# Two-layer hybrid mixer with selected attention, convolution, gating and merged branches

A Trainium2 kernel in Tile, and a series of changes to it. Each change is traced through the code, then its result is given.

The kernel streams weight chunks from DRAM into the `raw` ring and splits each into a high and a low float32r half in the `wh` and `wl` rings. `mm3` forms each product as three matmuls that accumulate in one PSUM bank. After a start phase that follows the string `START`, each layer is a row of calls of `step`: a step issues one group of matmuls on the tensor engine, while generators in `front`, `back` and `idle` issue vector, scalar and GpSimd work and give way at `HOP`, `PE` and `STEP`. Intermediate tiles of up to 2 KiB per partition share the 26 slots of the tag `t`, and some tables go through DRAM tiles such as `itabs`. The framework tracks the accesses to every tile and adds the waits, so the order in which the code issues accesses decides which of two dependent ones waits for the other.

## The inputs

The reference program's inputs, by name, type and shape:

~~~text
x: float32 [1, 512, 1024]
p: float32 [2, 1, 512, 256]
positions: int32 [1, 512]
g_pre: float32 [2, 1024]
w_in: float32 [2, 1024, 8100]
conv_w: float32 [2, 3, 256]
conv_b: float32 [2, 256]
ln_g: float32 [2, 256]
ln_b: float32 [2, 256]
w_spatial: float32 [2, 4, 128, 128]
b_spatial: float32 [2, 4, 128]
b_merge: float32 [2, 4096]
w_branch: float32 [2, 4, 256, 1024]
w_out: float32 [2, 1024, 1024]
g_post: float32 [2, 1024]
w_ple: float32 [2, 256, 1024]
w_ple_gate: float32 [2, 1024, 1024]
~~~

## The kernel

This version passes the check below. Parts that the changes do not touch are left out, as marked.

~~~python
import math
from contextlib import ExitStack
import numpy as np
import concourse.bass as bass
import concourse.tile as tile
from concourse import mybir
from concourse._compat import with_exitstack
from concourse.masks import make_identity
F32 = mybir.dt.float32
F32R = mybir.dt.float32r
BF16 = mybir.dt.bfloat16
I32 = mybir.dt.int32
AF = mybir.ActivationFunctionType
ALU = mybir.AluOpType
L = 2
S = 512
D = 1024
P = 128
NT = S // P
KT = D // P
W = 256
PLE = 256
EPS = 1e-6
IDX_SCALE = (4 * 32) ** -0.5
TOPK = 128
ROUNDS = TOPK // 8
QK_SCALE = 64 ** -0.5
MASKED = -3.0e38
TAKEN = -3.4028234663852886e38
BETWEEN = -3.2e38
FAR = -1.0e30
OFF = {}
_o = 0
for _n, _w in (("aq", 256), ("ak", 256), ("av", 256), ("iq", 128), ("ik", 32), ("iw", 4),
               ("bb", 256), ("bc", 256), ("bx", 256), ("cq", 256), ("ck", 256), ("cv", 256),
               ("du", 256), ("dv", 256), ("gate", 1024), ("merge", 4096)):
    OFF[_n] = (_o, _w)
    _o += _w
def _span(name, i=0, n=None):
    o, w = OFF[name]
    n = w if n is None else n
    return list(range(o + i, o + i + n))
TGROUPS = {
    "T1": _span("cv") + _span("ik") + _span("iw"),
    "T2": _span("av") + _span("dv"),
}
CCOLS = {(n, c): _span(n, P * c, P) for n in ("aq", "ak", "cq", "ck", "bb", "bc", "bx", "du") for c in range(2)}
CCOLS["iq", 0] = _span("iq")
CCOLS.update({(f"gate{n}", c): _span("gate", W * n + P * c, P) for n in range(4) for c in range(2)})
MERGES = (1, 3, 2, 0)
PAIRED = ("T1", "T2", "Y0", "Y1", "G0")
def tiles_of(cols):
    return 4 if cols <= 256 else 2
def chunk_plan():
    plan, step = [], 0
    for l in range(L):
# ... lines 57 to 59 left out
        def tgroup(name, cols, steps):
            nonlocal step
            n = tiles_of(cols)
            for c in range(KT // n):
                first, last = step, step + steps - 1
                if name in PAIRED and (l, name) != (0, "T1"):
                    first, last = step + c // 2, step + c // 2 + 2
                here.append(("t", n * cols, (name, c), first, last))
            step += steps
        def ccols(*names):
            nonlocal step
            for a in names:
                here.append(("c", KT * P, a, step, step))
                step += 1
        def both(n):
            return [(n, 0), (n, 1)]
        tgroup("T1", 292, 4)
        ccols(*both("cq"), *both("ck"), ("iq", 0), *both("aq"), *both("ak"))
        for c in range(2):
            ccols(("bc", c), ("bx", c), ("bb", c))
        ccols(*both("du"))
        tgroup("T2", 512, 4)
        for n in MERGES:
            ccols(*both(f"gate{n}"))
        for n in MERGES:
            for h in range(2):
                here.append(("w", 1024, (n, h), step, step + 3))
                ccols(*((f"merge{n}", dt) for dt in range(4 * h, 4 * h + 4)))
        for h in range(2):
            tgroup(f"Y{h}", 512, 4)
        here.append(("p", 1024, (l, 0), step, step))
        step += 1
        for h in range(2):
# ... lines 93 to 95 left out
PLAN = chunk_plan()
def lay_weights(w_in, w_branch, w_out, w_ple, w_ple_gate):
    parts = []
    def rows_in(a):
        return a.reshape(-1, P, a.shape[1]).transpose(1, 0, 2).reshape(P, -1)
# ... lines 101 to 104 left out
                h = slice(512 * int(g[1]), 512 * int(g[1]) + 512) if g[0] in "YG" else None
                src = w_in[l][:, TGROUPS[g]] if h is None else (w_out if g[0] == "Y" else w_ple_gate)[l][:, h]
                r = P * tiles_of(src.shape[1])
                a = rows_in(src[r * c:r * c + r])
            elif kind == "c":
                g, c = arg
                cols = CCOLS[arg] if arg in CCOLS else _span("merge", D * int(g[5]) + P * c, P)
                a = rows_in(w_in[l][:, cols])
            elif kind == "w":
                a = rows_in(w_branch[l][arg[0]][:, 512 * arg[1]:512 * arg[1] + 512])
            else:
                a = rows_in(w_ple[arg[0]][:, 512 * arg[1]:512 * arg[1] + 512])
            assert a.shape == (P, n)
            parts.append(np.ascontiguousarray(a).reshape(-1))
    return np.concatenate(parts)
QB, TB, SB, RAWB, WB, LEAD = 10, 26, 24, 2, 6, 4
STICKD, MIX0, SELECT0, ATTEND0, RATES = 3, 3, 8, 5, (1, 2, 3, 2)
START = ("i Q f s0 r0 P00 P01 s1 h0 r1 p1 w P02 P03 E00 t0 h1 e0 E01 A10,11 s2 B10,11 t1 E02 r2 E10 w E03 h2 e1 P12 s3 "
         "E11 P13 m00 r3 w E12 t2 m10 e2 h3 E13 m01,11 t3 e3 w m20,21 m30,31 T0 T1 w m02,12,22,32 T2 m03,13,23,33")
WARM = 3
HOP, PE, STEP, SUMS, ROOT = "hop", "pe", "step", "sums", "root"
def split_steps(chunks):
    out = []
    for k, (_, _, _, first, _) in enumerate(chunks):
        free = chunks[k - WB][4] if k >= WB else -2
        s = max(first - LEAD, free + 1, out[-1][0] if out else -1)
        if [o[0] for o in out].count(s) >= 1:
            s += 1
        s = min(s, first - 1)
        late = free >= s or bool(out) and out[-1] == (s, True)
        assert free <= s and (not out or out[-1] <= (s, late))
        out.append((s, late))
    return out
@with_exitstack
def hybrid_kernel(ctx: ExitStack, tc: tile.TileContext, w, x, p_t, pos, inv_freq, rows, small, ws_t, b_sp, out):
    nc = tc.nc
    V, A, G = nc.vector, nc.scalar, nc.gpsimd
    consts = ctx.enter_context(tc.tile_pool(name="consts", bufs=1))
    stream = ctx.enter_context(tc.tile_pool(name="stream", bufs=1))
    qpool = ctx.enter_context(tc.tile_pool(name="qpool", bufs=QB))
    tpool = ctx.enter_context(tc.tile_pool(name="tpool", bufs=TB))
    spool = ctx.enter_context(tc.tile_pool(name="spool", bufs=SB))
    psum = ctx.enter_context(tc.tile_pool(name="psum", bufs=8, space=bass.MemoryType.PSUM))
    dram = ctx.enter_context(tc.tile_pool(name="dram", bufs=1, space=bass.MemoryType.DRAM))
    ctx.enter_context(tc.manual_schedule())
    def T(name, shape=(P, 512), dt=F32):
        return tpool.tile(list(shape), dt, tag="t", name=name)
    def Q(name, dt=F32R):
        return qpool.tile([P, 4, S], dt, tag="q", name=name)
    def halves_cm(name):
        q = Q(name)
        return q[:, 0:2], q[:, 2:4]
    def halves_tm(name):
        q = Q(name).rearrange("p (a k) (b f) -> p a (k b) f", a=2, b=2)
        return q[:, 0], q[:, 1]
    def stacked(name):
        return Q(name).rearrange("p t (n a f) -> p t n a f", n=4, a=2)
    def sm(name, n, dt=F32):
        return spool.tile([P, n], dt, tag="s", name=name)
    def bank(name):
        return psum.tile([P, 512], F32, tag="ps", name=name)
    def load(dst, src):
        nc.sync.dma_start(dst, src)
        return dst
# ... lines 169 to 171 left out
    raws, halves = {}, {}
    state = {"load": 0, "split": 0, "use": 0, "step": 0}
    def load_to(i):
        while state["load"] < min(i, len(chunks)):
            k = state["load"]
            n = chunks[k][1]
            raws[k] = stream.tile([P, 1024], F32, tag="raw", name=f"raw{k}", bufs=RAWB)
            for c in ((0, n // 2), (n // 2, n)) if k == 0 else ((0, n),):
                src = bass.AP(tensor=w.tensor, offset=w.offset + offs[k] + c[0], ap=[[n, P], [1, c[1] - c[0]]])
                load(raws[k][:, c[0]:c[1]], src)
            state["load"] += 1
    def split_chunk(k):
        n = chunks[k][1]
        h = stream.tile([P, 1024], F32R, tag="wh", name=f"wh{k}", bufs=WB)
        lo = stream.tile([P, 1024], F32R, tag="wl", name=f"wl{k}", bufs=WB)
# ... lines 187 to 189 left out
        for c in (slice(0, n // 2), slice(n // 2, n)) if k == 0 else (slice(0, n),):
# ... lines 191 to 193 left out
            if k == 0:
                yield HOP
        load_to(k + 1 + RAWB)
    def due(late):
        k = state["split"]
        while k < len(chunks) and when[k] == (state["step"], late):
            yield split_chunk(k)
            k += 1
            state["split"] = k
    def take(n=1):
        k = state["use"]
        state["use"] += n
        for c in chunks[k:k + n]:
            assert c[3] <= state["step"] + n
        return list(range(k, k + n))
    def mm3(ps, a, b, start, stop):
        (ah, al), (bh, bl) = a, b
        nc.tensor.matmul(ps, ah, bh, start=start, stop=False)
        nc.tensor.matmul(ps, ah, bl, start=False, stop=False)
        nc.tensor.matmul(ps, al, bh, start=False, stop=stop)
    ROWS = (slice(0, 64), slice(64, 128))
    def half_h(h, src, scale=None):
        if scale is None:
            A.copy(h, src)
        else:
            A.mul(h, src, scale)
    def half_l(h, lo, src, scale=None):
        if scale is None:
            V.tensor_tensor(lo, src, h.bitcast(F32), op=ALU.subtract)
        else:
            V.scalar_tensor_tensor(lo, src, scale, h.bitcast(F32), op0=ALU.mult, op1=ALU.subtract)
    def split(h, lo, src, scale=None):
        half_h(h, src, scale)
        yield HOP
        half_l(h, lo, src, scale)
    front, back, idle = [], [], []
    chained, weights_first = [False], [True]
    def rounds(live):
        waiting = []
        while live:
            for g in list(live):
# ... lines 235 to 240 left out
                elif r is None:
                    for q in (front, back, idle):
                        if g in q:
                            q.remove(g)
        return waiting
    def step(mm=None):
        splits = list(due(False)) if mm else []
        if chained[0]:
            waiting = rounds(list(front))
            waiting += rounds(splits + back)
        else:
            waiting = rounds(splits) if weights_first[0] else []
            waiting += rounds(front + ([] if weights_first[0] else splits) + back)
        waiting += rounds(list(idle))
        if mm:
# ... lines 256 to 259 left out
        if mm:
            state["step"] += 1
    def later(g, n):
        for _ in range(n):
            yield STEP
        yield from g
    def settle(gens):
        while any(g in q for g in gens for q in (front, back, idle)):
            step()
    xin = {}
    def load_x(t):
        for hf in range(2):
            if (t % 2, hf) == (0, 0):
                xin["q"] = Q(f"x{t}", F32)
            xin[t, hf] = load(xin["q"][:, t % 2 * 2 + hf], x[t * P:(t + 1) * P, hf * 512:(hf + 1) * 512])
    def row(l, o, name):
        t = spool.tile([P, D], F32, tag="row", name=name, bufs=1)
        return load(t, bass.AP(tensor=rows.tensor, offset=rows.offset + l * 2560 + o, ap=[[0, P], [1, D]]))
    line = spool.tile([1, D], F32, tag="row", name="line", bufs=1)
    load(line, bass.AP(tensor=rows.tensor, offset=rows.offset, ap=[[0, 1], [1, D]]))
    fline = load(consts.tile([1, 48], F32, name="fline"), bass.AP(tensor=inv_freq.tensor, offset=inv_freq.offset, ap=[[0, 1], [1, 48]]))
    lift = consts.tile([1, P], F32, name="lift")
    V.memset(lift, 1.0)
    A.preload_act_table_set("silu_and_others")
    gpre = [bank(f"gpre{k}") for k in range(2)]
    zero = consts.tile([P, 512], BF16, name="zero")
    V.memset(zero, 0.0)
    cold = bank("cold")
    def warm(n):
        for _ in range(n):
            nc.tensor.matmul(cold, zero[:, :P], zero, start=True, stop=True)
    warm(WARM)
    for k in range(2):
        nc.tensor.matmul(gpre[k], lift, line[:, 512 * k:512 * k + 512], start=True, stop=True)
    freq = consts.tile([P, 48], F32, name="freq")
    praw = {}
    def load_pt(l):
        praw[l] = [load(T("praw"), p_t[l, :, k]) for k in range(2)]
    praw[0] = [load(T("praw"), p_t[0, :, 0])]
    load_to(1)
    praw[0].append(load(T("praw"), p_t[0, :, 1]))
    load_x(0)
    load_x(1)
# ... lines 303 to 307 left out
    prms = [load(consts.tile([P, 40], F32, name=f"prm{l}"), small[l]) for l in range(L)]
    posi = consts.tile([P, NT], I32, name="posi")
    nc.gpsimd.dma_start(posi, pos)
    ident = consts.tile([P, P], F32, name="ident")
    make_identity(nc, ident)
    neg_half = consts.tile([P, 1], F32, name="neg_half")
    G.memset(neg_half, -0.5)
    cosc = consts.tile([P, S], F32, name="cosc")
    sinc = consts.tile([P, S], F32, name="sinc")
    cos32 = consts.tile([P, NT, 2, 16], F32, name="cos32")
    sin32 = consts.tile([P, NT, 2, 16], F32, name="sin32")
    bias0 = consts.tile([P, P], F32, name="bias0")
    UNITS = ([(3, 0)], [(2, 0), (0, 384)], [(1, 0)])
    WIDTH = (512, 512, 256)
    where = {t: (u, c0) for u, ts in enumerate(UNITS) for t, c0 in ts}
    far = [consts.tile([P, 512], F32, name=f"far{u}") for u in range(2)]
    far.append(far[0][:, 256:])
    def make_tables():
# ... lines 326 to 343 left out
        V.tensor_scalar(turn2, ang, -1.0, None, op0=ALU.mult)
        V.tensor_tensor(turn2, ang, turn2, op=ALU.max)
        V.tensor_scalar(turn2, turn2, -1.0, float(np.float32(math.pi / 2)), op0=ALU.mult, op1=ALU.add)
        yield SUMS
        sn = T("sn", (P, NT, 48))
        A.activation(sn, ang, AF.Sin)
        cs = T("cs", (P, NT, 48))
        A.activation(cs, turn2, AF.Sin)
        yield SUMS
        s = slice(32, 48)
        V.tensor_scalar(sin32[:, :, 0], sn[:, :, s], -1.0, None, op0=ALU.mult)
        V.tensor_copy(sin32[:, :, 1], sn[:, :, s])
        for hf in range(2):
            V.tensor_copy(cos32[:, :, hf], cs[:, :, s])
        yield SUMS
        for o, n in ((32, 16), (0, 32)):
            wide = [T(i, (P, NT, P // n, n)) for i in ("cwide", "swide")]
            for hf in range(0, P // n, 2):
                s = slice(o, o + n)
                for w, x in zip(wide, (cs, sn)):
                    V.tensor_copy(w[:, :, hf], x[:, :, s])
                V.tensor_copy(wide[0][:, :, hf + 1], cs[:, :, s])
                V.tensor_scalar(wide[1][:, :, hf + 1], sn[:, :, s], -1.0, None, op0=ALU.mult)
            yield PE
            turned = [turn_blocks("wtr", w.rearrange("p t a f -> p (t a f)")) for w in wide]
            yield STEP
            to = (T("cosi"), T("sini")) if o else (cosc, sinc)
            for k, (d, ps) in enumerate(zip(to, turned)):
                A.copy(d.rearrange("p (b s) -> p b s", b=4), ps)
                if o:
                    nc.gpsimd.dma_start(itabs[k * P:(k + 1) * P], d)
    def make_masks():
        G.memset(bias0, 0.0)
        G.affine_select(out=bias0, in_=bias0, pattern=[[-1, P]], compare_op=ALU.is_ge, fill=FAR, base=0, channel_multiplier=1)
        for u in range(2):
            G.memset(far[u], 0.0)
            for t, c0 in UNITS[u]:
                dg = far[u][:, c0 + t * P:c0 + (t + 1) * P]
                G.affine_select(out=dg, in_=dg, pattern=[[-1, P]], compare_op=ALU.is_gt, fill=FAR, base=0, channel_multiplier=1)
    def rstd(v, parts, n):
        if len(parts) > 1:
            V.tensor_tensor(v, parts[0], parts[1], op=ALU.add)
            V.tensor_scalar(v, v, 1.0 / n, EPS, op0=ALU.mult, op1=ALU.add)
        else:
            V.tensor_scalar(v, parts[0], 1.0 / n, EPS, op0=ALU.mult, op1=ALU.add)
        yield HOP
        G.tensor_tensor(v, v, neg_half[:, :1].to_broadcast(list(v.shape)), op=ALU.pow)
    def rstd2(v, ss):
        V.scalar_tensor_tensor(v, ss[:, 1:2], 1.0 / D, ss[:, 0:1], op0=ALU.mult, op1=ALU.add)
        yield HOP
        G.tensor_tensor(v, v, neg_half[:, :1].to_broadcast(list(v.shape)), op=ALU.pow)
    def turn_blocks(name, src):
        ps = bank(name)
        for b in range(4):
            nc.tensor.transpose(ps[:, b * P:(b + 1) * P], src[:, b * P:(b + 1) * P], ident)
        return ps.rearrange("p (b s) -> p b s", b=4)
    hT = {}
    def new_hT():
        for q in range(2):
            hT[q] = (Q(f"hh{q}"), Q(f"hl{q}"))
    def split_turned(xT, t, ps, hops=1):
        s = slice(t * P, (t + 1) * P)
        for hf in range(2):
            half_h(xT[hf][0][:, :, s], ps[hf])
        for _ in range(hops):
            yield HOP
        for hf in range(2):
            half_l(xT[hf][0][:, :, s], xT[hf][1][:, :, s], ps[hf])
    def heads(x):
        return x.rearrange("p (n f) -> p n f", n=4)
    def weigh(out, v, j, n, wh, wl, start, stop):
        lhs = v[:, j, n].rearrange("p a f -> p (a f)")
        nc.tensor.matmul(out, lhs, wh, start=start, stop=False)
        nc.tensor.matmul(out, lhs, wl, start=False, stop=stop)
    def square(ps, dst):
        A.activation(T("junk"), ps, AF.Square, accum_out=dst)
    def tmm(ps, lhs, ks, t, cols, n, kts=range(KT), cs=slice(0, 512)):
        for kt in kts:
            h, lo = halves[ks[kt // n]]
            s = slice(kt % n * cols + cs.start, kt % n * cols + min(cs.stop, cols))
            mm3(ps, lhs(kt, t), (h[:, s], lo[:, s]), kt == 0, kt == KT - 1)
    def tgroup(lhs, cols, use, apart=None, finish=None):
        n = tiles_of(cols)
        ks = take(KT // n)
        for t in range(0, NT, 2) if apart is not None else ():
            banks = [bank("tg") for _ in range(2)]
            for hf in range(2):
                def mm():
                    for i in range(2):
                        tmm(banks[i][:, :cols], lhs, ks, t + i, cols, n, range(4 * hf, 4 * hf + 4))
                step(mm)
            front.append(use(t, banks[0]))
            front.append(later(use(t + 1, banks[1]), apart))
        for t in range(NT) if apart is None else ():
            if finish and t == NT - 1:
# ... lines 439 to 445 left out
            front.append(use(t, ps))
    def ccol(use):
        k, = take()
        ps = bank("cc")
        step(lambda: cmm(ps, k))
        front.append(use(ps))
    def cmm(ps, k):
        h, lo = halves[k]
        for kt in range(KT):
            s = slice(kt * P, (kt + 1) * P)
            mm3(ps, (h[:, s], lo[:, s]), (hT[kt // 4][0][:, kt % 4], hT[kt // 4][1][:, kt % 4]), kt == 0, kt == KT - 1)
    def hlhs(kt, t):
        s = slice(t * P, (t + 1) * P)
        return hT[kt // 4][0][:, kt % 4, s], hT[kt // 4][1][:, kt % 4, s]
    xdram = dram.tile([S, D], F32, name="xdram")
    itabs = dram.tile([2 * P, S], F32, name="itabs")
    pdram = dram.tile([L * S, 512], F32, name="pdram")
    new_hT()
    def first(t):
# ... lines 465 to 471 left out
        r = sm("rs", 1)
        yield from rstd2(r, ss)
        yield ROOT
        for k in range(2):
# ... lines 476 to 478 left out
        yield STEP
        yield from split_turned(hT, t, ps)
    def run_to(g, what):
        for r in g:
            if r == what:
                break
    def split_next(n=1):
        for _ in range(n):
            for _ in split_chunk(state["split"]):
                pass
            state["split"] += 1
    banks = {}
    take(6)
    pts, pps = {}, {}
    def split_p(l, ks=(0, 1)):
        for k in ks:
            q = (T("ph", dt=F32R), T("pl", dt=F32R))
            pts.setdefault(l, []).append(q)
            for _ in split(q[0], q[1], praw[l][k]):
                pass
    def split_first():
        g = split_chunk(0)
        for k in range(2):
            split_p(0, (k,))
            next(g)
            next(g)
        for _ in g:
            pass
        state["split"] = 1
    def frequencies():
        ps = bank("freq")[:, :48]
        nc.tensor.matmul(ps, lift, fline, start=True, stop=True)
        V.tensor_copy(freq, ps)
    def ple_mm(ps, pts, k, t, ks=(0, 1)):
        h, lo = halves[k]
        s = slice(t * P, (t + 1) * P)
        for i in ks:
            cs = slice(512 * i, 512 * i + 512)
            mm3(ps, (pts[i][0][:, s], pts[i][1][:, s]), (h[:, cs], lo[:, cs]), i == 0, i == 1)
    def ple_out(l, t):
        o = T("ple")
        if l and t < 2:
            V.tensor_scalar(o, pps.pop((l, t)), 0.5, None, op0=ALU.mult)
        else:
            A.mul(o, pps.pop((l, t)), 0.5)
        nc.gpsimd.dma_start(pdram[l * S + t * P:l * S + (t + 1) * P, :], o)
    def some(*tcs):
        for t, c in tcs:
            h, lo = halves[2 + c]
            if t not in banks:
                banks[t] = bank("tg")
            for i in range(2):
                kt, s = 2 * c + i, slice(292 * i, 292 * i + 292)
                mm3(banks[t][:, :292], hlhs(kt, t), (h[:, s], lo[:, s]), kt == 0, kt == KT - 1)
    gs = [first(t) for t in range(NT)]
    tables = make_tables()
    for o in START.split():
        if o == "i":
            split_first()
# ... lines 538 to 545 left out
        elif o[0] == "T":
            run_to(tables, SUMS)
        elif o[0] == "p":
            split_p(int(o[1]))
# ... lines 550 to 554 left out
        elif o[0] in "AB":
            for i in o[1:].split(","):
                l, t = int(i[0]), int(i[1])
                h, lo = halves[l]
# ... lines 559 to 566 left out
                    else:
                        nc.tensor.matmul(pps[l, t], pts[l][k][0][:, s], lo[:, cs], start=False, stop=k == 1)
        elif o[0] == "E":
            ple_out(int(o[1]), int(o[2]))
        elif o[0] == "m":
            some(*((int(i[0]), int(i[1])) for i in o[1:].split(",")))
        else:
            run_to(gs[int(o[1])], {"s": SUMS, "r": ROOT, "h": PE, "t": STEP, "e": None}[o[0]])
    make_masks()
    for prm in prms:
        V.tensor_scalar(prm[:, 8:40], prm[:, 8:40], 0.5, None, op0=ALU.mult)
    while when[state["split"]][0] < 4:
        split_next()
    state["step"] = 4
    t1_banks = banks
    back.append(tables)
    for l in range(L):
        prm = prms[l]
        def conv_w(c, i):
            return prm[:, 3 * c + i:3 * c + i + 1]
        def conv_b(c):
            return prm[:, 6 + c:7 + c]
        def b_merge(n, dt):
            return prm[:, 8 + 8 * n + dt:9 + 8 * n + dt]
        qT, iqT, iws, bias, gates, raw, oT = {}, {}, {}, {}, {}, {}, {}
        def rope(dst, src, cs, sn, heads, t, name):
            half = cs.shape[-1]
            n = heads * 2 * half
            d3 = dst.rearrange("p (h f) -> p h f", h=heads)
            s3 = src.rearrange("p (h f) -> p h f", h=heads)
            c3 = cs[:, t].rearrange("p a f -> p (a f)")[:, None, :].to_broadcast([P, heads, 2 * half])
            V.tensor_tensor(d3, s3, c3, op=ALU.mult)
            tmp = T(name)[:, :n].rearrange("p (h f) -> p h f", h=heads)
            for a in range(2):
                s2 = sn[:, t, a][:, None, :].to_broadcast([P, heads, half])
                V.tensor_tensor(tmp[:, :, a * half:(a + 1) * half], s3[:, :, (1 - a) * half:(2 - a) * half], s2, op=ALU.mult)
            V.tensor_tensor(d3, d3, tmp, op=ALU.add)
        vc = stacked("vc")
        ikT = T("ikT", dt=F32R)
        def use_t1(t, ps):
            half_h(vc[:, t, :, 0], heads(ps[:, 0:256]))
            iw = sm("iw", 4)
            V.tensor_scalar(iw, ps[:, 288:292], IDX_SCALE, None, op0=ALU.mult)
            iws[t] = iw
            r = T("ir")
            rope(r[:, :32], ps[:, 256:288], cos32, sin32, 1, t, "ropei")
            yield HOP
            half_l(vc[:, t, :, 0], vc[:, t, :, 1], heads(ps[:, 0:256]))
            sk = T("isk")[:, :P].rearrange("p (a b f) -> p a b f", a=2, b=2)
            rk = r[:, :32]
            rk2 = rk[:, None, :].to_broadcast([P, 2, 32])
            for a in range(2):
                A.copy(sk[:, a, 0].bitcast(F32R), rk)
            yield HOP
            V.tensor_tensor(sk[:, :, 1], rk2, sk[:, :, 0], op=ALU.subtract)
            yield STEP
            yield PE
            tk = bank("iktr")
            nc.tensor.transpose(tk[:, :P], sk.rearrange("p a b f -> p (a b f)"), ident)
            yield STEP
            V.tensor_copy(ikT[:, t * P:(t + 1) * P], tk[:, :P])
        if l:
            tgroup(hlhs, 292, use_t1, 1)
        else:
            for t in range(NT):
                front.append(later(use_t1(t, t1_banks[t]), t // 2))
        chained[0] = False
        cq, ck = Q("cq"), Q("ck")
        cql = [T(f"cql{h}", dt=F32R) for h in range(4)]
        def use_cq(c, ps):
            for b in range(2):
                half_h(cq[ROWS[b], 2 * c + b], ps[ROWS[b]], QK_SCALE)
            yield HOP
            for b in range(2):
                half_l(cq[ROWS[b], 2 * c + b], cql[2 * c + b][ROWS[b]], ps[ROWS[b]], QK_SCALE)
            yield HOP
            for b in range(2):
                for x in (cq[:, 2 * c + b], cql[2 * c + b]):
                    nc.gpsimd.dma_start(x[ROWS[1 - b]], x[ROWS[b]])
        def use_ck(c, ps):
            for b in range(2):
                half_h(ck[ROWS[b], 2 * c + b], ps[ROWS[b]])
            yield HOP
            for b in range(2):
                half_l(ck[ROWS[b], 2 * c + b], ck[ROWS[1 - b], 2 * c + b], ps[ROWS[b]])
        for use in (use_cq, use_ck):
            for c in range(2):
                ccol(lambda ps, use=use, c=c: use(c, ps))
        def stick(c, b):
            rs, n = ROWS[b], 2 * c + b
            z = {}
            def zmm(u):
                ps = bank("cz")
                for t, c0 in UNITS[u]:
                    o, ts = ps[:, c0:c0 + (t + 1) * P], slice(t * P, (t + 1) * P)
                    nc.tensor.matmul(o, cq[:, n, ts], ck[:, n, :(t + 1) * P], start=True, stop=False)
                    nc.tensor.matmul(o, cql[n][:, ts], ck[:, n, :(t + 1) * P], start=False, stop=True)
                return ps
            def turn(*js):
                ps, at, o = bank("ctr"), {}, 0
                for j in js:
                    at[j] = o
                    for t in range(j, NT):
                        u, c0 = where[t]
                        nc.tensor.transpose(ps[:, o:o + P], z[u][:, c0 + j * P:c0 + (j + 1) * P], ident)
                        o += P
                return ps[:, :o], at
            def halves_of(turned):
                for ps, at in turned:
                    wt = (T("cwh", dt=F32R), T("cwl", dt=F32R))
                    wh, wl = [w[:, :ps.shape[-1]] for w in wt]
                    half_h(wh, ps)
                    parts.append((wh, wl, at))
                yield HOP
                for (ps, _), (wh, wl, _) in zip(turned, parts):
                    half_l(wh, wl, ps)
            def weights():
                for wh, wl, at in parts:
                    for j, o in at.items():
                        s = slice(o, o + S - j * P)
                        weigh(av[:, j * P:], vc, j, n, wh[:, s], wl[:, s], j == 0, j == NT - 1)
# ... lines 688 to 713 left out
            parts = []
            yield from halves_of(turned)
            yield PE
            turned = [turn(2, 3)]
# ... lines 718 to 722 left out
            parts = []
            yield from halves_of(turned)
            yield STEP
            yield PE
            weights()
            yield STEP
            if b == 0:
                raw[2, c] = T("oc")
            o = raw[2, c][rs]
            A.copy(o, av[64:])
            yield HOP
            V.tensor_tensor(o, av[:64], o, op=ALU.add)
        def start_stick():
            A.preload_act_table_set("natural_log_exp_and_others")
            yield STEP
        back.append(start_stick())
        sticks = [later(stick(c, b), STICKD * (2 * c + b)) for c in range(2) for b in range(2)]
        back.extend(sticks)
        weights_first[0] = False
        itab = [load(T(n), itabs[k * P:(k + 1) * P]) for k, n in enumerate(("cosi", "sini"))]
        def use_iq(ps):
            (r, x), y = itab, T("iy")
            V.tensor_tensor(x, ps, x, op=ALU.mult)
            V.tensor_tensor(r, ps, r, op=ALU.mult)
            yield HOP
            for i in range(8):
                nc.gpsimd.dma_start(y[16 * (i ^ 1):16 * (i ^ 1) + 16, P:], x[16 * i:16 * i + 16, P:])
            yield STEP
            V.tensor_tensor(r[:, P:], r[:, P:], y[:, P:], op=ALU.add)
            yield HOP
            q = (x.bitcast(F32R), y.bitcast(F32R))
            yield from split(q[0][:, P:], q[1][:, P:], r[:, P:])
            yield HOP
            for h in range(4):
                iqT[h] = T("iqT", dt=F32R)
                for a in range(4):
                    nc.gpsimd.dma_start(iqT[h][32 * a:32 * a + 32, P:], q[a // 2][32 * h:32 * h + 32, P:])
        ccol(use_iq)
        def use_a(ks, c, ps):
            r, x, y = T("ar"), T("ax"), T("ay")
            V.tensor_tensor(x, ps, sinc, op=ALU.mult)
            V.tensor_tensor(r, ps, cosc, op=ALU.mult)
            yield HOP
            for i in range(4):
                nc.gpsimd.dma_start(y[32 * (i ^ 1):32 * (i ^ 1) + 32], x[32 * i:32 * i + 32])
            yield STEP
            V.tensor_tensor(r, r, y, op=ALU.add)
            yield HOP
            if ks:
                for b in range(2):
                    half_h(kT[ROWS[b], 2 * c + b], r[ROWS[b]])
                yield HOP
                for b in range(2):
                    half_l(kT[ROWS[b], 2 * c + b], kTl[ROWS[b], 2 * c + b], r[ROWS[b]])
                yield HOP
                for b in range(2):
                    for x in (kT, kTl):
                        nc.gpsimd.dma_start(x[ROWS[1 - b], 2 * c + b], x[ROWS[b], 2 * c + b])
            else:
                for b in range(2):
                    qT[c, b] = T("qT", dt=F32R)
                    half_h(qT[c, b][ROWS[b]], r[ROWS[b]], QK_SCALE)
                yield HOP
                for b in range(2):
                    half_l(qT[c, b][ROWS[b]], qT[c, b][ROWS[1 - b]], r[ROWS[b]], QK_SCALE)
        kT, kTl = Q("kT"), Q("kTl")
        for ks in range(2):
            for c in range(2):
                ccol(lambda ps, ks=ks, c=c: use_a(ks, c, ps))
        rate = {"select": 0}
        def select():
            bias[0] = bias0
            for i in range(1, NT):
                n = (i + 1) * P
                cur = T("cur")
                for h in range(4):
                    if h % 2 == 0:
                        yield PE
                        ps = [bank("sc") for _ in range(2)]
                        for k in range(2):
                            nc.tensor.matmul(ps[k][:, :n], iqT[h + k][:, i * P:(i + 1) * P], ikT[:, :n], start=True, stop=True)
                        yield STEP
                    if h == 0:
                        V.tensor_scalar(cur[:, :n], ps[0][:, :n], 0.0, iws[i][:, 0:1], op0=ALU.max, op1=ALU.mult)
                    else:
# ... lines 808 to 828 left out
        def attend():
            units = [(m2, n) for m2 in range(2) for n in range(4)]
            N = len(units)
            lg, pr, tr, av, pt = {}, {}, {}, {}, {}
            oT[0] = halves_cm("oTa")
            def blocks(m2):
                return [(j, (0, 1) if j <= 2 * m2 else (1,), 256 * j) for j in range(2 * m2 + 2)]
            for k in range(N + 3):
# ... lines 837 to 848 left out
                if 1 <= k < N + 1:
                    m2, _ = units[k - 1]
                    mx, total = sm("mx", 2), sm("total", 2)
                    pr[k - 1] = [(T("pr"), (2 * m2 + i + 1) * P) for i in range(2)]
                    for i, (e, w) in enumerate(pr[k - 1]):
                        V.tensor_tensor_reduce(out=e[:, :w], in0=lg[k - 1][i][:, :w], in1=bias[2 * m2 + i][:, :w], scale=1.0,
                                               scalar=TAKEN, op0=ALU.add, op1=ALU.max, accum_out=mx[:, i:i + 1])
                    V.tensor_scalar(mx, mx, -1.0, None, op0=ALU.mult)
                    yield HOP
                    for i, (e, w) in enumerate(pr[k - 1]):
                        A.activation(e[:, :w], e[:, :w], AF.Exp, bias=mx[:, i:i + 1], accum_out=total[:, i:i + 1])
                    yield HOP
# ... lines 861 to 866 left out
                if 1 <= k < N + 1:
                    V.reciprocal(total, total)
                    for i, (e, w) in enumerate(pr[k - 1]):
                        V.tensor_scalar(e[:, :w], e[:, :w], total[:, i:i + 1], None, op0=ALU.mult)
                if k >= 3:
                    yield HOP
                    yield from split(oT[0][0][rs, c, s], oT[0][1][rs, c, s], o)
                yield PE
                if 2 <= k < N + 2:
# ... lines 876 to 905 left out
                yield STEP
        idle.append(later(select(), SELECT0))
        rate["select"] = RATES[0]
        cur = {}
        def use_bc(c, ps):
            cur[c] = T("bc")
            A.copy(cur[c], ps)
            yield STEP
        def use_bx(c, ps):
            y, t = cur[c], T("bt")
            V.tensor_tensor(y, ps, y, op=ALU.mult)
            V.tensor_scalar(t, y, conv_w(c, 2), None, op0=ALU.mult)
            yield HOP
            for i in (1, 0):
                d = 2 - i
                V.scalar_tensor_tensor(t[:, d:], y[:, :S - d], conv_w(c, i), t[:, d:], op0=ALU.mult, op1=ALU.add)
            cur[c] = t
            yield STEP
        def use_bb(c, ps):
            t = cur[c]
            V.scalar_tensor_tensor(t, t, conv_b(c), ps, op0=ALU.add, op1=ALU.mult)
            raw[1, c] = t
            yield STEP
        for c in range(2):
            for f in (use_bc, use_bx, use_bb):
                ccol(lambda ps, f=f, c=c: f(c, ps))
        du = [T(f"du{c}") for c in range(2)]
        def use_du(c, ps):
            A.copy(du[c], ps)
            yield STEP
        rate["select"] = RATES[1]
        for c in range(2):
            ccol(lambda ps, c=c: use_du(c, ps))
        lnp = load(T("lnp"), bass.AP(tensor=rows.tensor, offset=rows.offset + l * 2560 + 2048, ap=[[0, P], [1, 512]]))
        ws = load(T("ws", (P, 4, P)), ws_t[l])
        bsp = T("bsp")[:, :W].rearrange("p (c s) -> p c s", c=2)
        for c in range(2):
            load(bsp[:, c], bass.AP(tensor=b_sp.tensor, offset=b_sp.offset + (4 * l + 2 * c) * P, ap=[[P, 2], [0, 64], [1, P]]))
        wsT = (T("wsh", (P, 4, P), F32R), T("wsl", (P, 4, P), F32R))
        vn = halves_tm("vn")
        def prepare_ws():
            G.affine_select(out=ws, in_=ws, pattern=[[0, 4], [1, P]], compare_op=ALU.is_ge, fill=0.0, base=0, channel_multiplier=-1)
            yield HOP
            yield from split(wsT[0], wsT[1], ws)
        va = stacked("va")
        def use_t2(t, ps):
# ... lines 952 to 954 left out
            V.bn_aggr(mv, st)
            yield from rstd(r, [mv[:, 1:2]], 1)
            yield HOP
            half_l(va[:, t, :, 0], va[:, t, :, 1], heads(ps[:, 0:W]))
# ... lines 959 to 962 left out
            yield HOP
            yield from split(vn[0][:, t], vn[1][:, t], vf)
        def mix():
            for c in range(2):
# ... lines 967 to 985 left out
                raw[3, c] = o
        back.append(prepare_ws())
        tgroup(hlhs, 512, use_t2, 1)
        back.append(later(mix(), MIX0))
        rate["select"] = RATES[2]
        def use_gate(n, c, ps):
# ... lines 992 to 1002 left out
            yield HOP
            yield from split(oT[n][0][:, c], oT[n][1][:, c], g)
        for n in MERGES:
            for c in range(2):
                ccol(lambda ps, n=n, c=c: use_gate(n, c, ps))
        rate["select"] = RATES[3]
        m, mT = {}, {}
        attending = later(attend(), ATTEND0)
        back.append(attending)
        def use_merge(n, dt, ps, z):
            g = T("g")
# ... lines 1014 to 1021 left out
            if n == MERGES[-1]:
                yield HOP
                if dt % 4 == 0:
                    mT[dt // 4] = (Q("mh"), Q("ml"))
                yield from split(mT[dt // 4][0][:, dt % 4], mT[dt // 4][1][:, dt % 4], m[dt], 0.5)
        for n in MERGES:
            if n == 0:
# ... lines 1029 to 1034 left out
                def mm():
                    cmm(ps, k)
                    wb = halves[kw]
                    for i in range(2):
                        s = slice(i * 512 + dt % 4 * P, i * 512 + dt % 4 * P + P)
                        mm3(z, (wb[0][:, s], wb[1][:, s]), (oT[n][0][:, i], oT[n][1][:, i]), i == 0, i == 1)
# ... lines 1041 to 1046 left out
        def load_res(t):
            for hf in range(2):
                res[t, hf] = load(T("res"), src[t * P:(t + 1) * P, hf * 512:(hf + 1) * 512])
        gpost = row(l, 1024, "gpost")
        y0, ssq = {}, {}
        def mlhs(kt, t):
            s = slice(t * P, (t + 1) * P)
            return mT[kt // 4][0][:, kt % 4, s], mT[kt // 4][1][:, kt % 4, s]
        def use_y0(t, ps):
            y0[t], ssq[t] = T("y0"), sm("ssq", 2)
            V.tensor_tensor(y0[t], ps, gpost[:, 0:512], op=ALU.mult)
            square(ps, ssq[t][:, 0:1])
            load_res(t)
            yield HOP
            V.tensor_scalar(ssq[t][:, 0:1], ssq[t][:, 0:1], 1.0 / D, EPS, op0=ALU.mult, op1=ALU.add)
        xT = {}
        def use_y1(t, ps):
# ... lines 1064 to 1067 left out
            r = sm("yrs", 1)
            yield from rstd2(r, ssq[t])
            yield HOP
            for hf, y in enumerate((y0[t], y1)):
                V.scalar_tensor_tensor(res[t, hf], y, r, res[t, hf], op0=ALU.mult, op1=ALU.add)
            yield PE
            tr = [turn_blocks("xtr", res[t, hf]) for hf in range(2)]
            yield STEP
            yield from split_turned(xT, t, tr)
        tgroup(mlhs, 512, use_y0, 0)
        for hf in range(2):
            xT[hf] = (Q(f"xh{hf}"), Q(f"xl{hf}"))
        def load_p():
            for k in range(2):
                pr = load(T("praw"), p_t[l, :, k])
                yield STEP
                q = (T("ph", dt=F32R), T("pl", dt=F32R))
                pts.append(q)
                yield from split(q[0], q[1], pr)
        back.append(load_p())
        chained[0] = True
        tgroup(mlhs, 512, use_y1, 1)
# ... lines 1090 to 1092 left out
            def mm():
                for t in range(NT):
                    ple_mm(banks[t], pts, k, t)
            step(mm)
            def use():
                for t in range(NT):
                    ple[t, 0] = T("ple")
                    A.mul(ple[t, 0], banks[t], 0.5)
                    yield HOP
            front.append(use())
        def xlhs(kt, t):
            h, lo = xT[kt // 4]
            s = slice(t * P, (t + 1) * P)
            return h[:, kt % 4, s], lo[:, kt % 4, s]
        more = l + 1 < L
        nxt = {"ss": {}}
        def finish(t, ps, cs):
            g = T("pg")[:, :cs.stop - cs.start]
            A.activation(g, ps, AF.Tanh, scale=0.5)
            yield HOP
            x1 = res[t, 1][:, cs]
            V.scalar_tensor_tensor(g, g, 1.0, ple[t, 1][:, cs], op0=ALU.add, op1=ALU.mult)
            V.tensor_tensor(x1, x1, g, op=ALU.add)
            nc.sync.dma_start(out[t * P:(t + 1) * P, 512 + cs.start:512 + cs.stop], x1)
# ... lines 1117 to 1165 left out
def kernel(**inputs):
# ... lines 1167 to 1187 left out
    aps = [nc.dram_tensor(k, v.shape, mybir.dt.from_np(v.dtype), kind="ExternalInput").ap() for k, v in ins.items()]
    o = nc.dram_tensor("out_0", (S, D), F32, kind="ExternalOutput").ap()
# ... lines 1190 to 1194 left out
~~~

## The check

Each version is built for the chip and then run in the instruction-level simulator with its race detector on. The run must end, and the outputs must be finite and agree with the reference within bounds. A version can fail by a data race (a PSUM bank conflict among them), a semaphore race, a deadlock, NaN or inf, wrong values, a read of memory that it has not written, or a refusal by the build. The simulator fills memory that was never written with NaN and refuses most reads of bytes that still belong to an earlier tile. Tile gives a tile its slot at its first write; tiles of one tag take their slots in the order in which the code first writes them, while other ready work may be reordered; a deadlock over slots is found when the kernel is built.

## Change 1, to the kernel above

This one passes the check and is taken as given; a later change starts from it.

~~~diff
--- before.py
+++ after.py
@@ -117,7 +117,7 @@
             assert a.shape == (P, n)
             parts.append(np.ascontiguousarray(a).reshape(-1))
     return np.concatenate(parts)
-QB, TB, SB, RAWB, WB, LEAD = 10, 26, 24, 2, 6, 4
+QB, TB, SB, RAWB, WB, LEAD = 10, 26, 24, 3, 6, 4
 STICKD, MIX0, SELECT0, ATTEND0, RATES = 3, 3, 8, 5, (1, 2, 3, 2)
 START = ("i Q f s0 r0 P00 P01 s1 h0 r1 p1 w P02 P03 E00 t0 h1 e0 E01 A10,11 s2 B10,11 t1 E02 r2 E10 w E03 h2 e1 P12 s3 "
          "E11 P13 m00 r3 w E12 t2 m10 e2 h3 E13 m01,11 t3 e3 w m20,21 m30,31 T0 T1 w m02,12,22,32 T2 m03,13,23,33")
@@ -278,11 +278,11 @@
     line = spool.tile([1, D], F32, tag="row", name="line", bufs=1)
     load(line, bass.AP(tensor=rows.tensor, offset=rows.offset, ap=[[0, 1], [1, D]]))
     fline = load(consts.tile([1, 48], F32, name="fline"), bass.AP(tensor=inv_freq.tensor, offset=inv_freq.offset, ap=[[0, 1], [1, 48]]))
-    lift = consts.tile([1, P], F32, name="lift")
+    lift = T("lift")[:1, :P]
     V.memset(lift, 1.0)
     A.preload_act_table_set("silu_and_others")
     gpre = [bank(f"gpre{k}") for k in range(2)]
-    zero = consts.tile([P, 512], BF16, name="zero")
+    zero = T("zero", dt=BF16)
     V.memset(zero, 0.0)
     cold = bank("cold")
     def warm(n):
~~~

## Change 2, on top of change 1

~~~diff
--- before.py
+++ after.py
@@ -579,7 +579,7 @@
         split_next()
     state["step"] = 4
     t1_banks = banks
-    back.append(tables)
+    back.append(later(tables, 2))
     for l in range(L):
         prm = prms[l]
         def conv_w(c, i):
@@ -606,10 +606,10 @@
         def use_t1(t, ps):
             half_h(vc[:, t, :, 0], heads(ps[:, 0:256]))
             iw = sm("iw", 4)
-            V.tensor_scalar(iw, ps[:, 288:292], IDX_SCALE, None, op0=ALU.mult)
+            V.tensor_scalar(iw, ps[:, 416:420], IDX_SCALE, None, op0=ALU.mult)
             iws[t] = iw
             r = T("ir")
-            rope(r[:, :32], ps[:, 256:288], cos32, sin32, 1, t, "ropei")
+            rope(r[:, :160], ps[:, 256:416], cos32, sin32, 5, t, "ropei")
             yield HOP
             half_l(vc[:, t, :, 0], vc[:, t, :, 1], heads(ps[:, 0:256]))
             sk = T("isk")[:, :P].rearrange("p (a b f) -> p a b f", a=2, b=2)
~~~

The change starts the remainder of `tables` two steps later and makes `use_t1` rope five heads from `ps[:, 256:416]` and take `iw` from `ps[:, 416:420]`. Two things are to be checked: whether `make_tables` stores `itabs` before the loads into `itab` are issued, and whether the matmuls have written `ps[:, 256:420]` with the values that `use_t1` takes from it.

In layer 0 the four `ccol` calls for `cq` and `ck` make four steps between `back.append(later(tables, 2))` and the loads into `itab`. `later` yields `STEP` in steps one and two. The pass `(32, 16)` is built and turned in step three, and step four issues `nc.gpsimd.dma_start(itabs[k * P:(k + 1) * P], d)`. The stores precede the loads.

`some` takes `banks[t] = bank("tg")` and writes only `banks[t][:, :292]`, the 256 + 32 + 4 columns of `T1`. Layer 0 hands these banks to `use_t1` as `t1_banks[t]`. There `V.tensor_scalar(iw, ps[:, 416:420], IDX_SCALE, None, op0=ALU.mult)` reads four columns, all beyond 291. `rope` reads 124 more such columns, but it stands behind `iw` on the vector queue, so `iw` is met first.

The eight banks served earlier `ps` tiles, among them the `pps` accumulators that `ple_out` drains. Those columns still belong to such a tile, and the read is refused. A chip would scale by leftovers: the Trainium skill's PSUM page says that unwritten bytes keep old data.

Verdict: it reads memory that it has not written, or goes out of bounds.

Result: the version read memory that it had not written, or went out of bounds.

~~~text
RuntimeError: Attempt to read data for psum tensor tg_332 (id: 17) accessed memory that's potentially conflicting with
  - ple_175 (line 165, id: 7)
~~~

## Change 3, to the kernel above

This one passes the check and is taken as given; a later change starts from it.

~~~diff
--- before.py
+++ after.py
@@ -741,9 +741,9 @@
         weights_first[0] = False
         itab = [load(T(n), itabs[k * P:(k + 1) * P]) for k, n in enumerate(("cosi", "sini"))]
         def use_iq(ps):
-            (r, x), y = itab, T("iy")
-            V.tensor_tensor(x, ps, x, op=ALU.mult)
-            V.tensor_tensor(r, ps, r, op=ALU.mult)
+            r, x, y = T("ir"), T("ix"), T("iy")
+            V.tensor_tensor(x, ps, itab[1], op=ALU.mult)
+            V.tensor_tensor(r, ps, itab[0], op=ALU.mult)
             yield HOP
             for i in range(8):
                 nc.gpsimd.dma_start(y[16 * (i ^ 1):16 * (i ^ 1) + 16, P:], x[16 * i:16 * i + 16, P:])
~~~

## Change 4, to the kernel above

~~~diff
--- before.py
+++ after.py
@@ -356,7 +356,7 @@
         for hf in range(2):
             V.tensor_copy(cos32[:, :, hf], cs[:, :, s])
         yield SUMS
-        for o, n in ((32, 16), (0, 32)):
+        for o, n in ((0, 32), (32, 16)):
             wide = [T(i, (P, NT, P // n, n)) for i in ("cwide", "swide")]
             for hf in range(0, P // n, 2):
                 s = slice(o, o + n)
~~~

The change swaps the two passes at the end of `make_tables`, so that `cosc` and `sinc` are built before the tables stored in `itabs`. Two things are to be checked: whether both stores to `itabs` are issued before the loads into `itab`, and whether `cosc` and `sinc` are complete before `use_a` reads them.

The last `T` item of `START` leaves `tables` at the `yield SUMS` in front of the two passes. A pass builds `wide`, waits at `yield PE` for the matmul part of its step, turns the blocks and ends the step at `yield STEP`; its copies come in the next step. With `(0, 32)` first, step one builds it. Step two copies it and builds `(32, 16)`. Step three copies `cosi` and `sini` and issues both `nc.gpsimd.dma_start(itabs[k * P:(k + 1) * P], d)`. In layer 0 the calls of `ccol` for `cq` and `ck` make four steps before the loads into `itab`. Three is less than four, so each load follows its store in code order and waits for it.

The destination depends on `o`, by `if o else (cosc, sinc)`, and not on the order of the passes. `cosc` and `sinc` are therefore copied in step two. `ccol` for `iq` is step five and the first one for `aq` is step six; `front.append(use(ps))` comes after that step, so `use_a` first reads them in step seven.

Verdict: it passes the check.

Result: the version passed the check.

## Change 5, on top of change 3

~~~diff
--- before.py
+++ after.py
@@ -356,7 +356,7 @@
         for hf in range(2):
             V.tensor_copy(cos32[:, :, hf], cs[:, :, s])
         yield SUMS
-        for o, n in ((32, 16), (0, 32)):
+        for o, n in ((0, 32), (32, 16)):
             wide = [T(i, (P, NT, P // n, n)) for i in ("cwide", "swide")]
             for hf in range(0, P // n, 2):
                 s = slice(o, o + n)
@@ -579,7 +579,7 @@
         split_next()
     state["step"] = 4
     t1_banks = banks
-    back.append(tables)
+    back.append(later(tables, 2))
     for l in range(L):
         prm = prms[l]
         def conv_w(c, i):
@@ -750,7 +750,7 @@
             yield STEP
             V.tensor_tensor(r[:, P:], r[:, P:], y[:, P:], op=ALU.add)
             yield HOP
-            q = (x.bitcast(F32R), y.bitcast(F32R))
+            q = (T("iqh", dt=F32R), T("iql", dt=F32R))
             yield from split(q[0][:, P:], q[1][:, P:], r[:, P:])
             yield HOP
             for h in range(4):
~~~

The change builds `cosc` and `sinc` before the `itabs` tables, starts the remainder of `tables` two steps later, and gives the split in `use_iq` new tiles `iqh` and `iql`. Two things are to be checked: whether the `t` tag has slots for the tiles `use_iq` now keeps live, and whether the stores to `itabs` are issued before the loads into `itab`.

While it fills `iqT`, `use_iq` used to hold `x`, `y` and up to four `iqT` tiles, which is six slots. Now `x` is last read by the DMAs into `y`, and `y` by the add, both ahead of the split. So `iqh`, `iql` and four `iqT` tiles make six again, and the first place holds.

In layer 0 four steps, the `ccol` calls for `cq` and `ck`, lie between `back.append(later(tables, 2))` and the loads into `itab`. Steps one and two are spent on the two `STEP` yields of `later`. Step three builds and turns the pass `(0, 32)`. Step four copies `cosc` and `sinc`, builds and turns `(32, 16)` and stops at `yield STEP`. The loads are issued next. Only step five, `ccol(use_iq)`, reaches `nc.gpsimd.dma_start(itabs[k * P:(k + 1) * P], d)`.

The dependency therefore runs the wrong way: the store must wait for the load. The load reads a DRAM tile that nothing has written, which the simulator has filled with NaN; a chip would read arbitrary bytes as rotation tables.

Verdict: it produces NaN or inf.

Result: the version produced NaN or inf.

~~~text
NonfiniteError: itabs_141 has 65536 nan elements, 100%
~~~

## Change 6, to the kernel above

~~~diff
--- before.py
+++ after.py
@@ -750,7 +750,7 @@
             yield STEP
             V.tensor_tensor(r[:, P:], r[:, P:], y[:, P:], op=ALU.add)
             yield HOP
-            q = (x.bitcast(F32R), y.bitcast(F32R))
+            q = (T("iqh", dt=F32R), T("iql", dt=F32R))
             yield from split(q[0][:, P:], q[1][:, P:], r[:, P:])
             yield HOP
             for h in range(4):
~~~

The change makes `use_iq` split its result into new tiles `iqh` and `iql` instead of reusing `x` and `y` through bitcasts. Two things are to be checked: whether the 26 slots of the `t` tag can serve the two extra tiles before the `iqT` tiles without a cycle of waits, and whether the DMAs into `iqT` read only columns that `split` has written.

`x` is last read by the eight DMAs into `y`, and `y` is last read by `V.tensor_tensor(r[:, P:], r[:, P:], y[:, P:], op=ALU.add)`. Both come before the split in code order. The split first writes `iqh` in `half_h` and `iql` in `half_l`. Between the add and the split only `r` of the tiles of `use_iq` is live, where the kernel kept three tiles. During the split `r`, `iqh` and `iql` make three, as `r`, `x` and `y` did. During the DMAs `iqh`, `iql` and four `iqT` tiles make six, as `x`, `y` and four did. All are 512 four-byte columns, so the slot size stays too. No first write meets more live tiles than in the passing kernel, and a wait for the slots of `x` or `y` is on earlier instructions, so no circle arises.

`split` writes `q[0][:, P:]` and `q[1][:, P:]` on all 128 partitions. The DMAs read `q[a // 2][32 * h:32 * h + 32, P:]` with `a // 2` in 0 to 1 and `h` in 0 to 3, which is exactly those columns and partitions 0 to 127.

Verdict: it passes the check.

Result: the version passed the check.

## Change 7, to the kernel above

~~~diff
--- before.py
+++ after.py
@@ -579,7 +579,7 @@
         split_next()
     state["step"] = 4
     t1_banks = banks
-    back.append(tables)
+    back.append(later(tables, 2))
     for l in range(L):
         prm = prms[l]
         def conv_w(c, i):
~~~

The change wraps `tables` in `later`, so the remaining passes of `make_tables` start two steps later. Two things are to be checked: whether the stores to `itabs` are still issued before the loads into `itab`, and whether `cosc` and `sinc` are still written before `use_a` first reads them.

The last `T` item of `START` leaves `tables` at the `yield SUMS` in front of its two passes, so `cos32` and `sin32` are already written. In layer 0 four steps, two `ccol` calls each for `cq` and `ck`, separate `back.append(later(tables, 2))` from the loads into `itab`. `later` uses steps one and two for its `STEP` yields. Step three builds the pass `(32, 16)`, turns it after `yield PE` and ends at `yield STEP`. Step four copies `cosi` and `sini` and issues both `nc.gpsimd.dma_start(itabs[k * P:(k + 1) * P], d)`. The loads come after step four, so each one follows its store in code order and waits for its completion.

Step four also builds and turns the pass `(0, 32)`. Step five, the one of `ccol(use_iq)`, runs `A.copy` into `cosc` and `sinc`. The first `aq` column is step six, and `ccol` executes `front.append(use(ps))` only after that step. `use_a` therefore issues its first reads of `sinc` and `cosc` in step seven, two steps behind the copies.

Verdict: it passes the check.

Result: the version passed the check.
